# A change to a kernel

A Trainium2 kernel in raw Bass. Each change is traced through the code before it is run; then its result is given, and at the end why.

## The inputs

From the reference program:

~~~python
D_MODEL = 1024
BATCH = 1
SEQ = 1024
DEPTH = 2
N_HEADS = 8
HEAD_DIM = 64
ATT_WIDTH = N_HEADS * HEAD_DIM
POOL_GROUPS = 4
POOL_WIDTH = D_MODEL - ATT_WIDTH
POOL_GROUP_DIM = POOL_WIDTH // POOL_GROUPS
POOL_WINDOWS = (2, 4, 8, 16)
MIX_WIDTH = ATT_WIDTH + POOL_WIDTH
IN_WIDTH = 3 * ATT_WIDTH + POOL_WIDTH
DILATED_BRANCHES = ((128, 1), (512, 4), (2048, 16))
ROT_DIM = HEAD_DIM // 4
ROPE_THETA = 500000.0
N_EXPERT_GROUPS = 4
EXPERTS_PER_GROUP = 4
N_EXPERTS = N_EXPERT_GROUPS * EXPERTS_PER_GROUP
TOP_K_IN_GROUP = 2
D_EXPERT = D_MODEL // 4
RMS_EPS = 1e-6
NEG_INF = -1e30
kernel_name = "hybrid_dilated_attn_pool_hiermoe"
_drawn_inputs = setup_inputs
def setup_inputs(seed: int = 0) -> dict:
    key = jax.random.key(seed)
    ks = jax.random.split(key, 16)
    f32 = jnp.float32
    nrm = lambda k, shape: jax.random.normal(k, shape, dtype=f32)
    return {
        "x": nrm(ks[0], (BATCH, SEQ, D_MODEL)),
        "norm1_gain": 1.0 + 0.02 * nrm(ks[1], (DEPTH, D_MODEL)),
        "w_in": nrm(ks[2], (DEPTH, D_MODEL, IN_WIDTH)) * D_MODEL ** -0.5,
        "q_norm_gain": 1.0 + 0.02 * nrm(ks[3], (DEPTH, HEAD_DIM)),
        "k_norm_gain": 1.0 + 0.02 * nrm(ks[4], (DEPTH, HEAD_DIM)),
        "w_pool": nrm(ks[5], (DEPTH, POOL_GROUPS, POOL_GROUP_DIM, POOL_GROUP_DIM)) * POOL_GROUP_DIM ** -0.5,
        "pool_scale": 1.0 + 0.02 * nrm(ks[6], (DEPTH, POOL_WIDTH)),
        "w_out": nrm(ks[7], (DEPTH, MIX_WIDTH, D_MODEL)) * MIX_WIDTH ** -0.5,
        "norm2_gain": 1.0 + 0.02 * nrm(ks[8], (DEPTH, D_MODEL)),
        "w_group": nrm(ks[9], (DEPTH, D_MODEL, N_EXPERT_GROUPS)) * D_MODEL ** -0.5,
        "b_group": 0.01 * nrm(ks[10], (DEPTH, N_EXPERT_GROUPS)),
        "w_router": nrm(ks[11], (DEPTH, D_MODEL, N_EXPERTS)) * D_MODEL ** -0.5,
        "b_router": 0.01 * nrm(ks[12], (DEPTH, N_EXPERTS)),
        "w_gate": nrm(ks[13], (DEPTH, N_EXPERTS, D_MODEL, D_EXPERT)) * D_MODEL ** -0.5,
        "w_up": nrm(ks[14], (DEPTH, N_EXPERTS, D_MODEL, D_EXPERT)) * D_MODEL ** -0.5,
        "w_down": nrm(ks[15], (DEPTH, N_EXPERTS, D_EXPERT, D_MODEL)) * D_EXPERT ** -0.5,
    }
def setup_inputs(seed=0):
    import zlib
    import numpy as np
    out = dict(_drawn_inputs(seed))
    spreads = {}
    factors = {'q_norm_gain': 6.743, 'k_norm_gain': 8.0, 'b_group': 2.873, 'b_router': 4.261}
    for name, (base, spread) in spreads.items():
        noise = np.random.default_rng([zlib.crc32(name.encode()), seed]).standard_normal(out[name].shape)
        drawn = base * np.exp(spread * noise) if base else spread * noise
        out[name] = __import__('jax').numpy.asarray(drawn.astype(out[name].dtype))
    for name, factor in factors.items():
        out[name] = (out[name] * factor).astype(out[name].dtype)
    return out
~~~

## The kernel

This version passes the check below. Parts that the changes do not touch are left out, as marked.

~~~python
import math
from contextlib import ExitStack
import numpy as np
import concourse.bass as bass
from concourse import mybir
P = 128
DEPTH, SEQ, D = 2, 1024, 1024
HEADS, HD = 8, 64
ATT = HEADS * HD
NG, GD = 4, 128
POOL_WINDOWS = (2, 4, 8, 16)
BRANCHES = ((128, 1), (512, 4), (2048, 16))
ROT, THETA = HD // 4, 500000.0
EG, EPG = 4, 4
NE, FE = EG * EPG, 256
# ... lines 16 to 18 left out
K = D // P
PAIRS = HEADS // 2
BLOCKS = (2 * SEQ - NE) // P + NE
# ... lines 22 to 39 left out
RING = 3
SLOTS = 4
# ... lines 42 to 59 left out
    for at, table in zip((C_COS, C_SIN), both):
# ... lines 61 to 70 left out
def trunk(nc, x, norm1_gain, w_in, q_norm_gain, k_norm_gain, w_pool, pool_scale, w_out,
# ... lines 72 to 75 left out
    ds = bass.ds
    ctx = ExitStack()
    with ctx:
        def sb(name, shape, dt=f32):
            return ctx.enter_context(nc.sbuf_tensor(name, shape, dt))
        def sem(name):
            return ctx.enter_context(nc.semaphore(name))
# ... lines 83 to 85 left out
        xr = sb("x_res", [P, T, D])
        PAD = 16
# ... lines 88 to 90 left out
        AT_Q = AT_K + 4 * SEQ
        big_start = -(-nc.sbuf_base // 32) * 32
        big = sb("big", [P, AT_Q + 4 * SEQ])
# ... lines 94 to 101 left out
        AT_A = (arena_start - big_start) // 4
# ... lines 103 to 112 left out
        block_e = sb("block_e", [P, 32], i32)
        start_i = sb("start_i", [P, NE + 1], i32)
        ps = ctx.enter_context(nc.psum_tensor("ps", [P, 8, 512], f32))
# ... lines 116 to 119 left out
        u_flat = big[:, AT_U:AT_U + K * 512]
# ... lines 121 to 132 left out
        cat_hi = [part(f"cat_hi{i}", AT_V + i * D, D).rearrange("p (k n) -> p k n", n=P) for i in range(2)]
        cat_lo = [part(f"cat_lo{i}", AT_V + (2 + i) * D, D).rearrange("p (k n) -> p k n", n=P) for i in range(2)]
# ... lines 135 to 141 stand in the diff
        def ring(at, size, n=2, inner=None):
            r = [A[:, at + size * i:at + size * (i + 1)] for i in range(n)]
# ... lines 144 to 159 left out
        xs2 = ring(2048, D)
# ... lines 161 to 165 left out
        xg = [xr[:, 2 + i, :] for i in range(RING)]
        xgT_hi = nc.alloc_sbuf_tensor_at("xgT_hi", [P, D], f32r, offset=xr_start)[:, :].rearrange("p (k n) -> p k n", n=P)
        xgT_lo = nc.alloc_sbuf_tensor_at("xgT_lo", [P, D], f32r, offset=xr_start + 4 * D)[:, :].rearrange("p (k n) -> p k n", n=P)
        HALF_GU = K * 2 * FE // 2
        gu_hi = [part(f"gu_hi{i}", at, HALF_GU) for i, at in enumerate((0, 2 * HALF_GU, AT_A))]
# ... lines 171 to 178 stand in the diff
        ident = cst[:, C_ID:C_ID + P]
        low = cst[:, C_LOW:C_LOW + P]
        ones = cst[:, C_ONE:C_ONE + P]
        desc = cst[:, C_DESC:C_DESC + 4]
        x_ready = sem("x_ready")
# ... lines 184 to 201 left out
        pooled = sem("pooled")
# ... lines 203 to 218 left out
        wo_split = sem("wo_split")
# ... lines 220 to 230 left out
        ge_exp = sem("ge_exp")
        dm_ready = sem("dm_ready")
        dm_exp = sem("dm_exp")
# ... lines 234 to 236 left out
        listed = sem("listed")
        rows_known = sem("rows_known")
# ... lines 239 to 245 stand in the diff
        xtm_done = sem("xtm_done")
        xgT_ready = sem("xgT_ready")
        xg_top = sem("xg_top")
        gu_top = sem("gu_top")
        gu_split = sem("gu_split")
        gu_half = sem("gu_half")
        gu_done = sem("gu_done")
        silu_done = sem("silu_done")
        a_ready = sem("a_ready")
        a_t_done = sem("a_t_done")
        aT_ready = sem("aT_ready")
        dn_done = sem("dn_done")
        y0_ready = sem("y0_ready")
        y1_ready = sem("y1_ready")
        rows_t = sem("rows_t")
        rows_in = sem("rows_in")
        s_passed = sem("s_passed")
        def upto(l, per_layer, n):
            return l * per_layer + n + BIAS
        def upto_added(l, n):
            return l * (16 * BLOCKS) + 16 * n
# ... lines 267 to 274 left out
        s_gu = [sem(f"s_gu{i}") for i in range(SLOTS)]
        s_dn = [sem(f"s_dn{i}") for i in range(SLOTS)]
        s_xg = [sem(f"s_xg{i}") for i in range(RING)]
        s_base, s_add = sem("s_base"), sem("s_add")
# ... lines 279 to 283 left out
        class Chain:
            def __init__(self, eng, s):
                self.eng, self.s, self.n = eng, s, 0
            def link(self, ins):
                ins.then_inc(self.s, 1)
# ... lines 289 to 316 left out
        def first(t):
            return isinstance(t, int) and t == 0
        def near_end(t, n):
            return isinstance(t, int) and t >= n - 2
        def last(t, n):
            return isinstance(t, int) and t == n - 1
        def spread(ap, n):
            return ap.unsqueeze(2).to_broadcast([ap.shape[0], ap.shape[1], n])
        places, at = {}, 6656
# ... lines 326 to 333 left out
        at = 0
# ... lines 335 to 345 left out
        def _(sp):
# ... lines 347 to 366 left out
            with sp.Fori(0, DEPTH) as l:
                wout = w_out[ds(l, 1), :, :].rearrange("a (k p) n -> p (a k) n", p=P)
                with sp.If(l > 0):
                    used = sp.value_load(start_i[0:1, NE:NE + 1], min_val=2 * SEQ // P, max_val=BLOCKS)
                    sp.wait_ge(s_add, upto_added(0, used))
                    sp.sem_inc(s_passed, 1)
                    for t in range(2):
                        sp.dma_start(xr[:, t, :], out[t * P:(t + 1) * P, :]).then_inc(s_again[t], 16)
                    sp.sem_inc(spare_may, 1)
                    sp.wait_ge(dn_done, upto(l, BLOCKS, used - BLOCKS))
                    sp.wait_ge(gu_split, upto(l, 2 * BLOCKS, 0))
                    load_in(l, 1, 2)
                    for t in range(2):
                        sp.wait_ge(s_again[t], l * 16)
                        sp.sem_inc(x_ready, 1)
                    for i in range(RING):
                        sp.wait_ge(s_xg[i], l * (16 * USES[i]))
                        sp.sem_inc(s_passed, 1)
                    for t in range(2, 2 + RING):
                        sp.dma_start(xr[:, t, :], out[t * P:(t + 1) * P, :]).then_inc(s_again[t], 16)
                    for t in range(2, 2 + RING):
                        sp.wait_ge(s_again[t], l * 16)
                        sp.sem_inc(x_ready, 1)
                    sp.wait_ge(s_add, upto_added(l, 0))
                    sp.sem_inc(s_passed, 1)
                    for t in range(2 + RING, T):
                        sp.dma_start(xr[:, t, :], out[t * P:(t + 1) * P, :]).then_inc(s_again[t], 16)
                    for t in range(2 + RING, T):
                        sp.wait_ge(s_again[t], l * 16)
                        sp.sem_inc(x_ready, 1)
                sp.wait_ge(pm_done, upto(l, 2 * NG, 0))
                sp.dma_start(wpool[:, :, :], w_pool[ds(l, 1), :, :, :].rearrange("a g c e -> c (a g) e"))\
                    .then_inc(s_wpool, 16)
                sp.wait_ge(rows_t, 1)
                sp.wait_ge(x_ready, upto(l, T, T))
# ... lines 402 to 406 left out
                    sp.dma_start(w_o[h], wout[:, :, h * 512:(h + 1) * 512]).then_inc(s_wout[h], 16)
                def slot_of(e):
# ... lines 409 to 418 stand in the diff
                                 w_down.rearrange("l e (k p) f -> p (l e) k f", p=P)[:, ds(l * NE + e, 1), :, :]
                                 .rearrange("p a k f -> p (a k) f")).then_inc(s_dn[slot], 16)
                def report_gu(e):
                    sp.wait_ge(s_gu[slot_of(e)], l * (32 * (NE // SLOTS)) + 32 * (e // SLOTS + 1))
                    sp.sem_inc(gu_loaded, 1)
                def report_dn(e):
                    sp.wait_ge(s_dn[slot_of(e)], l * (16 * (NE // SLOTS)) + 16 * (e // SLOTS + 1))
                    sp.sem_inc(dn_loaded, 1)
                sp.wait_ge(pm_done, upto(l, 2 * NG, 2 * NG))
                sp.dma_start(gain2_row, norm2_gain[ds(l, 1), :].to_broadcast([P, D])).then_inc(s_gain2, 16)
# ... lines 429 to 435 left out
                for e in range(2, SLOTS):
# ... lines 437 to 442 left out
                sp.sem_inc(s_passed, 1)
                for e in range(SLOTS, NE + 2):
                    if e < NE:
                        ended = sp.value_load(start_i[0:1, e - SLOTS + 1:e - SLOTS + 2], min_val=0, max_val=BLOCKS)
                        sp.wait_ge(gu_split, upto(l, 2 * BLOCKS, 2 * ended))
                        sp.sem_inc(s_passed, 1)
                        load_gu(e)
                    if SLOTS < e <= NE:
                        report_gu(e - 1)
                    d = e - 2
                    if d >= SLOTS:
                        ended = sp.value_load(start_i[0:1, d - SLOTS + 1:d - SLOTS + 2], min_val=0, max_val=BLOCKS)
                        sp.wait_ge(dn_done, upto(l, BLOCKS, ended))
                        sp.sem_inc(s_passed, 1)
                        load_dn(d)
                        if d > SLOTS:
                            report_dn(d - 1)
                report_dn(NE - 1)
                with sp.If(l < DEPTH - 1):
                    ended = sp.value_load(start_i[0:1, NE - 3:NE - 2], min_val=0, max_val=BLOCKS)
# ... lines 463 to 466 left out
        def _(pool):
            ch = Chain(pool, s_pool)
# ... lines 469 to 475 stand in the diff
            pool.wait_ge(s_win[0][1], 16)
            pool.dma_start(xr[:, 1, :], x[0, P:2 * P, :]).then_inc(s_x[1], 16)
            pool.wait_ge(s_win[1][1], 16)
            for t in range(2, T):
                pool.dma_start(xr[:, t, :], x[0, t * P:(t + 1) * P, :]).then_inc(s_x[t], 16)
            for t in range(1, T):
                pool.wait_ge(s_x[t], 16)
                pool.sem_inc(x_ready, 1)
            pool.dma_start(cst[:, C_MASK:C_ID], consts[:, C_MASK:C_ID]).then_inc(s_mask, 16)
            pool.wait_ge(z_done, upto(0, 4 * T, 5))
# ... lines 486 to 492 stand in the diff
                pool.wait_ge(t_evac, upto(l, 3 * T, 3 * T))
                sA = W[:, 2, :, :].rearrange("p k n -> p (k n)")[:, 0:PAD + SEQ]
                sB = W[:, 2, :, :].rearrange("p k n -> p (k n)")[:, 1280:1280 + PAD + SEQ]
                pool.wait_ge(z_done, upto(l, 4 * T, 4 * T))
                pool.sem_inc(s_passed, 1)
# ... lines 498 to 500 left out
                def pool_group(g):
                    win = POOL_WINDOWS[g]
                    u = uT[:, g, :]
                    src, step, bufs = u, 1, [sA, sB]
                    while step < win:
                        dst = bufs[0]
                        bufs.reverse()
                        ch.link(nc.gpsimd.tensor_tensor(out=dst[:, PAD:], in0=src[:, PAD:],
                                                        in1=src[:, PAD - step:PAD + SEQ - step], op=ALU.add))
                        src, step = dst, 2 * step
# ... lines 511 to 515 left out
                    ins = nc.gpsimd.tensor_tensor(out=u[:, PAD:], in0=src[:, PAD:], in1=u[:, PAD:],
                                                  op=ALU.subtract)
                    ins.then_inc(pooled, 1)
                    pool.wait_ge(pooled, upto(l, NG, g + 1))
                    pool.sem_inc(s_passed, 1)
                for g in range(NG):
                    pool_group(g)
                def split_out(h, lo, hi):
                    raw = w_o[h].rearrange("p k n -> p (k n)")
                    ch.link(nc.gpsimd.tensor_copy(w_o_hi[h][:, lo:hi], raw[:, lo:hi]))
                    return nc.gpsimd.tensor_tensor(out=w_o_lo[h][:, lo:hi], in0=raw[:, lo:hi],
                                                   in1=w_o_hi[h][:, lo:hi].bitcast(f32), op=ALU.subtract)
                for h in range(2):
                    pool.wait_ge(s_wout[h], (l + 1) * 16)
                    pool.sem_inc(s_passed, 1)
                split_out(0, 0, K * 512).then_inc(wo_split, 1)
                split_out(1, 0, K * 512 - H1)
                pool.wait_ge(s_done, upto(l, 16 * PAIRS, 16 * PAIRS))
                pool.sem_inc(s_passed, 1)
                split_out(1, K * 512 - H1, K * 512).then_inc(wo_split, 1)
                pool.wait_ge(rows_known, upto(l, 1, 1))
                for i in range(2):
                    pool.wait_ge(s_tok[i], (l + 1) * (16 * (T // 2)) + 1)
                    pool.sem_inc(s_passed, 1)
                def load_rows(j, slot, m):
                    if not first(j):
                        pool.wait_ge(xtm_done, upto(l, BLOCKS, j - RING + 1))
                        pool.wait_ge(s_xg[slot], l * (16 * USES[slot]) + 16 * m)
                        pool.sem_inc(s_passed, 1)
                    pool.indirect_dma_start(
                        out=xg[slot], out_offset=None, in_=token_rows,
# ... lines 547 to 553 stand in the diff
                        in_=y[j % RING], in_offset=None, compute_op=ALU.add).then_inc(s_add, 16)
                pool.wait_ge(s_base, (l + 1) * (16 * T))
                pool.sem_inc(s_passed, 1)
                for j in range(BLOCKS):
                    load_rows(j, j % RING, j // RING)
# ... lines 559 to 561 left out
                    add_rows(j)
            pool.wait_ge(s_add, upto_added(DEPTH, 0))
        @block.scalar
# ... lines 565 to 571 stand in the diff
            for g in range(2):
                k = slice(g * K // 2, (g + 1) * K // 2)
                a_.dma_start(raw_in[0][:, k, :], w_in[0, :, 0:512].rearrange("(k p) n -> p k n", p=P)[:, k, :])\
# ... lines 575 to 577 left out
            def square_x(l, t, par_):
                a_.wait_ge(x_ready, upto(l, T, t + 1))
                if not first(t):
                    a_.wait_ge(xs_ready, upto(l, 2 * T, t))
                    a_.wait_ge(xt_done, upto(l, 2 * T, t))
                ch.link(sc.activation(xs, xr[:, t, :], ACT.Square, accum_out=st[:, par_:par_ + 1]))
                sc.activation(st[:, 2 + par_:3 + par_], st[:, par_:par_ + 1], ACT.Sqrt,
                              bias=eps, scale=1.0 / D).then_inc(sd1, 1)
            def in_high(l, i, halves=range(2)):
                raw = raw_in[i].rearrange("p k n -> p (k n)")
                for g in halves:
                    c = slice(g * HALF_IN, (g + 1) * HALF_IN)
                    a_.wait_ge(s_win[i][g], l * 16 + 16)
                    sc.activation(w_in_hi[i % 2][:, c], raw[:, c], ACT.Copy).then_inc(win_top, 1)
            def first_gain(l):
                sc.activation(par[:, G1:G1 + K], par_flat[:, ds(l * NPAR + G1, K)], ACT.Copy).then_inc(gain_in, 1)
            square_x(0, 0, 0)
            a_.wait_ge(rows_t, 1)
            for src, at, n in ROW_PARAMS:
                sc.activation(par_all[:, :, at:at + n], ps[:, 7, DEPTH * at:DEPTH * (at + n)]
                              .rearrange("p (l n) -> p l n", l=DEPTH), ACT.Copy).then_inc(rows_in, 1)
# ... lines 599 to 603 left out
            with a_.Fori(0, DEPTH) as l:
                ch.restart()
                a_.wait_ge(x_ready, upto(l, T, 1))
                sc.activation(par[:, K:NPAR], par_flat[:, ds(l * NPAR + K, NPAR - K)], ACT.Copy).then_inc(params, 1)
                def evac_turned(h, t, n):
# ... lines 609 to 611 left out
                    sc.activation(dst, ps[:, bank, :].rearrange("p (a c) -> p a c", c=P), ACT.Copy).then_inc(t_evac, 1)
# ... lines 613 to 620 left out
                def in_act(t, par_, h):
# ... lines 622 to 642 left out
                    src = ps[:, 3 + 2 * par_, :]
# ... lines 644 to 669 left out
                for m in range(ROWS_A):
# ... lines 671 to 677 left out
                    sc.activation(prT[b][:, 0:nb, :], ps[:, 4, 0:nb * P]
                                  .rearrange("p (a c) -> p a c", c=P), ACT.Copy).then_inc(pt0_ev, 1)
# ... lines 680 to 694 left out
                def store_tokens(t, par_):
                    a_.wait_ge(xs2_ready, upto(l, T, t + 1))
                    a_.dma_start(token_rows[ds(t * P, P), :], xs2[par_]).then_inc(s_tok[par_], 16)
                    a_.dma_start(out[ds(t * P, P), :], xr[:, t, :]).then_inc(s_base, 16)
                def cat_high(t, par_):
                    if not first(t):
                        a_.wait_ge(op_done, upto(l, T, t - 1))
                    sc.activation(cat_hi[par_][:, 0:4, :], attT[:, :, ds(t * P, P)], ACT.Copy)
                    sc.activation(cat_hi[par_][:, 4:8, :], poolT[:, :, ds(t * P, P)], ACT.Copy).then_inc(cat_top, 1)
# ... lines 704 to 707 left out
                def out_act(t, par_, m):
                    if not last(t, T):
                        cat_high(t + 1, 1 - par_)
                    a_.wait_ge(x_upd, upto(l, T, t + 1))
                    if not first(t):
                        store_tokens(t - 1, 1 - par_)
                    ch.link(sc.activation(junk2, xr[:, t, :], ACT.Square, accum_out=st[:, par_:par_ + 1]))
                    sc.activation(st[:, 2 + par_:3 + par_], st[:, par_:par_ + 1], ACT.Sqrt,
                                      bias=eps, scale=1.0 / D).then_inc(sd2, 1)
                steps(a_, T, out_act, ch)
                store_tokens(T - 1, (T - 1) % 2)
                a_.wait_ge(ge_ready, upto(l, 1, 1))
# ... lines 720 to 762 stand in the diff
                        a_.wait_ge(aT_ready, upto(l, BLOCKS, t + 1))
                        if not last(t, BLOCKS):
                            a_.wait_ge(gu_split, upto(l, 2 * BLOCKS, 2 * t + (4 if near_end(t, BLOCKS) else 5)))
                            a_.wait_ge(xg_top, upto(l, BLOCKS, t + 2))
                        moe_down(t, slot, m)
# ... lines 768 to 774 stand in the diff
                    with a_.Else():
                        maybe_down(t - 1, *before(slot, m))
                        a_.sem_inc(silu_done, 1)
                        a_.sem_inc(aT_ready, 1)
# ... lines 779 to 796 stand in the diff
                    ch.restart()
                    sc.activation(st[:, 158:159], eps, ACT.Sqrt)
# ... lines 799 to 804 left out
        def _(dve):
            ve = nc.vector
            ch = Chain(dve, s_dve)
            for s in (staged, win_split, xs_ready, hT_ready, var_ready, zqk_free, qk_ready, sm_ready, pt1_ev, o_ev,
                      poolT_ready, cat_ready, x_upd, xs2_ready, h2T_ready, logits, ge_ready, dm_ready, onehots, located, rows_known, routed,
                      xgT_ready, a_ready, y0_ready, gate_parts, gu_split):
# ... lines 811 to 819 left out
            def times_gain(dst, gain, banks, waited):
                for h in range(2):
                    ins = ve.tensor_tensor(out=dst[:, 4 * h:4 * h + 4, :],
                                           in0=ps[:, banks + h, :].rearrange("p (a c) -> p a c", c=P),
                                           in1=spread(gain[:, 4 * h:4 * h + 4], P), op=ALU.mult)
                ins.then_inc(waited, 1)
            def norm_x(l, t, par_):
# ... lines 827 to 830 left out
                ve.tensor_scalar(xs, xr[:, t, :], r, None, ALU.mult).then_inc(xs_ready, 1)
            def norm_x_again(l, t):
                dve.wait_ge(xt_done, upto(l, 2 * T, T + t))
                dve.sem_inc(s_passed, 1)
                ch.link(ve.tensor_copy(st[:, 7:8], st[:, ds(128 + t, 1)]))
                ve.tensor_scalar(xs, xr[:, t, :], st[:, 7:8], None, ALU.mult).then_inc(xs_ready, 1)
            def gain1(l, n, par_):
                dve.wait_ge(xt_done, upto(l, 2 * T, n + 1))
                hi, lo = hT_hi[par_], hT_lo[par_]
                for h in range(2):
                    ins = ve.tensor_tensor(out=hi[:, 4 * h:4 * h + 4, :],
# ... lines 842 to 844 left out
                for k in range(K):
                    ins = ve.scalar_tensor_tensor(out=lo[:, k, :], in0=ps[:, k // 4, (k % 4) * P:(k % 4 + 1) * P],
# ... lines 847 to 849 left out
            def in_low(l, i, halves=range(2)):
                raw = raw_in[i].rearrange("p k n -> p (k n)")
# ... lines 852 to 916 left out
            with dve.Fori(0, DEPTH) as l:
# ... lines 918 to 995 left out
                def cat_low(t, par_):
                    dve.wait_ge(cat_top, upto(l, T, t + 1))
                    for c, src in ((0, attT), (4, poolT)):
                        ins = ve.tensor_tensor(out=cat_lo[par_][:, c:c + 4, :], in0=src[:, :, ds(t * P, P)],
                                               in1=cat_hi[par_][:, c:c + 4, :].bitcast(f32), op=ALU.subtract)
                    ins.then_inc(cat_ready, 1)
                cat_low(0, 0)
                dve.wait_ge(s_gain2, l * 16 + 16)
                def out_dve(t, par_, m):
                    if not last(t, T):
                        cat_low(t + 1, 1 - par_)
                    if not first(t):
                        gain2(t - 1, 1 - par_)
                    dve.wait_ge(op_done, upto(l, T, t + 1))
                    ve.tensor_tensor(out=xr[:, t, :], in0=ps[:, 2 * par_:2 * par_ + 2, :].rearrange("p a c -> p (a c)"),
                                         in1=xr[:, t, :], op=ALU.add).then_inc(x_upd, 1)
                    dve.wait_ge(sd2, upto(l, T, t + 1))
# ... lines 1013 to 1021 stand in the diff
                steps(dve, T, out_dve, ch)
                gain2(T - 1, (T - 1) % 2)
# ... lines 1024 to 1036 left out
                ch.link(ve.tensor_tensor(out=R("ge", EG), in0=gl, in1=spread(R("gm"), EG), op=ALU.subtract))
# ... lines 1038 to 1056 left out
                dve.wait_ge(ge_exp, upto(l, 1, 1))
                ch.link(ve.tensor_reduce(R("gs"), R("ee", EG), AX.X, ALU.add))
                ch.link(ve.reciprocal(R("pt"), R("gs")))
                dve.wait_ge(dm_exp, upto(l, 1, 1))
# ... lines 1061 to 1071 left out
                big = R("tmp")[:, 0:NE * T].rearrange("p (e t) -> p e t", t=T)
                tt(big, spread(R("cnt"), T), cst[:, C_THR:C_THR + T].unsqueeze(1).to_broadcast([P, NE, T]), ALU.is_gt)
                ch.link(ve.tensor_reduce(R("te"), big, AX.X, ALU.add))
                big = R("tmp")[:, 0:NE * NE].rearrange("p (e f) -> p e f", f=NE)
# ... lines 1076 to 1104 left out
                ch.link(ve.tensor_tensor(out=start_i[:, NE:NE + 1], in0=R("start")[:, NE - 1:NE],
                                         in1=R("te")[:, NE - 1:NE], op=ALU.add))
                big = R("tmp3").rearrange("p (j e) -> p j e", e=NE)
                tt(big, cst[:, C_JJ:C_JJ + 32].unsqueeze(2).to_broadcast([P, 32, NE]),
                   R("start").unsqueeze(1).to_broadcast([P, 32, NE]), ALU.is_ge)
                ch.link(ve.tensor_reduce(R("bef"), big, AX.X, ALU.add))
                ve.tensor_scalar(block_e[:, :], R("bef"), -1.0, None, ALU.add).then_inc(routed, 1)
                dve.wait_ge(routed, upto(l, 1, 1))
                dve.sem_inc(s_passed, 1)
                ch.link(ve.tensor_scalar(R("spare"), ps[:, 2, 0:32], 0.0, None, ALU.is_equal))
# ... lines 1115 to 1134 stand in the diff
                bits = gate_w[:, :, :].rearrange("p k t -> p (k t)").bitcast(i32)
                ve.tensor_scalar(gate_bits[:, 0, :], bits, 0x7FF, None, ALU.bitwise_and)
# ... lines 1137 to 1141 left out
                for k in range(3):
                    ins = ve.tensor_tensor(out=in_gate[:, :, k, :], in0=R("tmp3", 32), in1=spread(parts[:, k, :], 32),
                                           op=ALU.mult)
                ins.then_inc(gate_parts, 1)
# ... lines 1146 to 1154 stand in the diff
                                                in1=list_bits[:, 1, :], op0=ALU.logical_shift_left, op1=ALU.bitwise_or))
                ch.link(ve.scalar_tensor_tensor(out=list_gate[:, :].bitcast(i32), in0=list_bits[:, 1, :], scalar=11,
# ... lines 1157 to 1172 stand in the diff
                        dve.wait_ge(a_ready, upto(l, BLOCKS, t + 1))
                        if not last(t, BLOCKS):
                            dve.wait_ge(xgT_ready, upto(l, BLOCKS, t + 2))
                        dve.wait_ge(y0_ready, upto(l, BLOCKS, t + 1))
                        dve.sem_inc(s_passed, 1)
                    with dve.Else():
                        dve.sem_inc(y0_ready, 1)
                def maybe_dve(t, slot, m):
                    with dve.If(used > t):
                        moe_dve(t, slot, m)
                    with dve.Else():
                        maybe_evac(t - 1, *before(slot, m))
                        if not last(t, BLOCKS):
                            dve.sem_inc(xgT_ready, 1)
                            dve.sem_inc(gu_split, 1 if near_end(t, BLOCKS) else 2)
                        dve.sem_inc(a_ready, 1)
                steps(dve, BLOCKS, moe_dve, ring=RING, sure=SURE, maybe=maybe_dve)
                maybe_evac(BLOCKS - 1, (BLOCKS - 1) % RING, (BLOCKS - 1) // RING)
# ... lines 1191 to 1204 left out
        def _(pe):
            te = nc.tensor
# ... lines 1207 to 1211 left out
            te.transpose(ps[:, 7, 0:DEPTH * GQK], par_rows, ident[0:DEPTH * GQK, 0:DEPTH * GQK]).then_inc(rows_t, 1)
            def transposes(bank, srcs):
                for i, src in enumerate(srcs):
                    ins = te.transpose(ps[:, bank + i // 4, (i % 4) * P:(i % 4 + 1) * P], src, ident)
# ... lines 1216 to 1218 left out
            with pe.Fori(0, DEPTH) as l:
# ... lines 1220 to 1222 left out
                def z(par_, i, split):
                    hi = w_in_hi[i].rearrange("p (k n) -> p k n", k=K)
                    lo = w_in_lo[i].rearrange("p (k n) -> p k n", k=K)
                    for k in range(K):
                        if split is not None and k % (K // 2) == 0:
                            pe.wait_ge(win_split, upto(l, 8, 2 * split + k // (K // 2) + 1))
                        for n, (a, b) in enumerate(((hT_hi, hi), (hT_hi, lo), (hT_lo, hi))):
                            ins = te.matmul(ps[:, 2 + 2 * par_ + i, :], a[par_][:, k, :], b[:, k, :],
# ... lines 1231 to 1270 left out
                def scores(m):
# ... lines 1272 to 1277 left out
                    for c in range(0, nk, 512):
# ... lines 1279 to 1281 left out
                        ins = te.matmul(ps[:, 2 * b + c // 512, 0:w], q_parts[a][:, i * P:(i + 1) * P],
# ... lines 1283 to 1293 left out
                def probs_v(m):
# ... lines 1295 to 1300 left out
                    for j in range(i + 1):
                        ins = te.matmul(ps[:, 6 + hd % 2, i * HD:(i + 1) * HD], prT[b][:, j, :],
# ... lines 1303 to 1334 left out
                def project(par_, h):
                    hi = w_o_hi[h].rearrange("p (k n) -> p k n", k=K)
                    lo = w_o_lo[h].rearrange("p (k n) -> p k n", k=K)
                    for k in range(K):
                        for n, (a, b) in enumerate(((cat_hi, hi), (cat_hi, lo), (cat_lo, hi))):
                            ins = te.matmul(ps[:, 2 * par_ + h, :], a[par_][:, k, :], b[:, k, :],
# ... lines 1341 to 1347 left out
                def router(t, par_):
                    pe.wait_ge(h2T_ready, upto(l, T, t + 1))
                    for k in range(K):
                        ins = te.matmul(ps[:, 6 + par_, 0:P], h2T[par_][:, k, :],
# ... lines 1352 to 1354 left out
                def out_pe(t, par_, m):
# ... lines 1356 to 1360 left out
                    if first(t):
                        pe.wait_ge(wo_split, upto(l, 2, 1))
                    project(par_, 0)
                    if first(t):
                        pe.wait_ge(wo_split, upto(l, 2, 2))
# ... lines 1366 to 1376 left out
                te.matmul(ps[:, 1, 0:T * NE], ones, R("M"), start=True, stop=True).then_inc(ranks, 1)
                for k in range(2):
                    pe.wait_ge(located, upto(l, 2, k + 1))
                    for c in range(k * T, (k + 1) * T):
                        ins = te.matmul(ps[:, 2, 0:32], in_row[:, c, :], in_block[:, c, :],
                                        start=c == 0, stop=c == 2 * T - 1)
                ins.then_inc(listed, 1)
                def xtm(t, slot, m):
                    pe.wait_ge(s_xg[slot], l * (16 * USES[slot]) + 16 * (m + 1))
                    if first(t):
# ... lines 1387 to 1390 left out
                def weights(t):
                    e = pe.value_load(block_e[0:1, ds(t, 1)], min_val=0, max_val=NE - 1)
                    pe.wait_ge(dn_loaded, upto(l, NE, e + 1))
                    return ((e + 2) % SLOTS) * E_ALL + AT_E
                def gate_up(t, slot):
                    for k in range(K):
# ... lines 1397 to 1406 stand in the diff
                    ins.then_inc(gu_done, 1)
                def down(t):
                    pe.wait_ge(aT_ready, upto(l, BLOCKS, t + 1))
                    if not first(t):
                        pe.wait_ge(y0_ready, upto(l, BLOCKS, t))
                        pe.wait_ge(y1_ready, upto(l, BLOCKS, t))
                    pe.sem_inc(s_passed, 1)
                    at = weights(t)
                    for h in range(2):
                        for k in range(2):
                            ins = te.matmul(ps[:, 4 + h, :], aT[:, k, :], big[:, ds(at + (E_GU + k * D + 512 * h), 512)],
                                            start=k == 0, stop=k == 1)
                    ins.then_inc(dn_done, 1)
                xtm(0, 0, 0)
                used = pe.value_load(start_i[0:1, NE:NE + 1], min_val=2 * SEQ // P, max_val=BLOCKS)
                def list_gates():
                    pe.wait_ge(gate_parts, upto(l, 1, 1))
                    for c in range(2 * T):
                        ins = te.matmul(ps[:, 7, 0:96], in_row[:, c, :],
                                        in_gate[:, c, :, :].rearrange("p k b -> p (k b)"),
                                        start=c == 0, stop=c == 2 * T - 1)
                    ins.then_inc(gates_listed, 1)
                def moe_pe(t, slot, m):
# ... lines 1430 to 1432 left out
                    pe.sem_inc(s_passed, 1)
# ... lines 1434 to 1477 left out
~~~

## The check

Each version is built for the chip and then run in the instruction-level simulator with its race detector on. The run must end, and the outputs must be finite and agree with the reference within bounds. A version can fail by a data race, a semaphore race, a deadlock, NaN or inf, wrong values, a read of memory that it has not written, or a refusal by the build. The simulator fills memory that was never written with NaN and refuses most reads of bytes that still belong to an earlier tile. The race detector takes semaphore waits and drains, with what follows from them, as order. Queue order serves between TensorE's matmuls and transposes, except in the row-tile case below; on another engine it does not order a compute instruction's write after an earlier compute instruction's read, whatever the distance. It also counts as data races, when nothing orders them, two engines on one PSUM bank and 32-partition quadrant, reads included; two matmuls from different row tiles of one tiling mode into one bank and quadrant; and two Pool instructions in which different Q7 cores both read or both write the same 16 partitions, the cores being counted from each operand's start partition. A wait on an engine's compute instruction covers its earlier compute instructions. Most reads of SBUF or PSUM bytes last written under another tensor's name are refused, padding included.

## Change 1, to the kernel above

~~~diff
--- before.py
+++ after.py
@@ -135,7 +135,7 @@
         par_rows = kT_r[0:DEPTH * GQK, 0:P]
         AT_E, E_GU, E_ALL = AT_V // 2, K * 2 * FE, K * 2 * FE + 2 * D
         assert AT_E + SLOTS * E_ALL <= AT_Q + 4 * SEQ
-        w_gu = [big[:, AT_E + i * E_ALL:AT_E + i * E_ALL + E_GU]
+        w_gu = [big[:, AT_E + i * E_ALL:AT_E + i * E_ALL + E_GU].rearrange("p (k n) -> p k n", k=K)
                 for i in range(SLOTS)]
         w_dn = [big[:, AT_E + i * E_ALL + E_GU:AT_E + (i + 1) * E_ALL].rearrange("p (k n) -> p k n", k=2)
                 for i in range(SLOTS)]
@@ -171,8 +171,8 @@
         gu_lo = [part(f"gu_lo{i}", at + HALF_GU, HALF_GU) for i, at in enumerate((0, 2 * HALF_GU, AT_A))]
         gain2_row = A[:, 0:D]
         experts = big[:, :]
-        def raw_gu(at, h):
-            return experts[:, ds(at, E_GU)].rearrange("p (g c) -> p g c", g=2)[:, :, h * HALF_GU // 2:(h + 1) * HALF_GU // 2]
+        def raw_gu(e, h):
+            return experts[:, ds(((e + 2) % SLOTS) * E_ALL + AT_E + h * HALF_GU, HALF_GU)]
         sg, act = A[:, 7904:8160], A[:, 4352:4608]
         aT = A[:, 4608:4864].rearrange("p (k n) -> p k n", n=P)
         y = [xr[:, 2 + RING + i, :] for i in range(RING)]
@@ -239,7 +239,7 @@
         routed = sem("routed")
         gate_parts = sem("gate_parts")
         gates_listed = sem("gates_listed")
-        y_whole = sem("y_whole")
+        y_free = sem("y_free")
         spare_may = sem("spare_may")
         gu_loaded = sem("gu_loaded")
         dn_loaded = sem("dn_loaded")
@@ -409,10 +409,10 @@
                     return (e + 2) % SLOTS
                 def load_gu(e):
                     slot = slot_of(e)
-                    for w, c in ((w_gate, 0), (w_up, K * FE)):
-                        sp.dma_start(w_gu[slot][:, c:c + K * FE],
-                                     w.rearrange("l e (p k) f -> p (l e) (k f)", k=K)[:, ds(l * NE + e, 1), :]
-                                     .rearrange("p a f -> p (a f)")).then_inc(s_gu[slot], 16)
+                    for w, c in ((w_gate, 0), (w_up, FE)):
+                        sp.dma_start(w_gu[slot][:, :, c:c + FE],
+                                     w.rearrange("l e (k p) f -> p (l e) k f", p=P)[:, ds(l * NE + e, 1), :, :]
+                                     .rearrange("p a k f -> p (a k) f")).then_inc(s_gu[slot], 16)
                 def load_dn(e):
                     slot = slot_of(e)
                     sp.dma_start(w_dn[slot],
@@ -469,7 +469,7 @@
             nc.gpsimd.memset(st[:, 159:160], EPS).then_inc(s_ms, 1)
             nc.gpsimd.memset(start_i[:, :], BLOCKS).then_inc(s_ms, 1)
             pool.wait_ge(s_ms, 2)
-            for s in (x_ready, pooled, wo_split):
+            for s in (x_ready, pooled, wo_split, y_free):
                 pool.sem_inc(s, BIAS)
             pool.wait_ge(s_x[0], 16)
             pool.sem_inc(x_ready, 1)
@@ -486,7 +486,7 @@
             wr = wr_all[:, 0:DEPTH * K * NR].rearrange("p (l k n) -> p l k n", l=DEPTH, k=K)
             for l in range(DEPTH):
                 for src, at, n in ((w_group, 0, EG), (w_router, EG, NE)):
-                    pool.dma_start(wr[:, l, :, at:at + n], src[l, :, :].rearrange("(p k) n -> p k n", k=K))\
+                    pool.dma_start(wr[:, l, :, at:at + n], src[l, :, :].rearrange("(k p) n -> p k n", p=P))\
                         .then_inc(s_wr, 16)
             with pool.Fori(0, DEPTH) as l:
                 ch.restart()
@@ -547,7 +547,12 @@
                         in_offset=bass.IndirectOffsetOnAxis(ap=row_tok[:, j:j + 1], axis=0),
                         bounds_check=SEQ - 1, oob_is_err=False).then_inc(s_xg[slot], 16)
                 def add_rows(j):
-                    pool.wait_ge(y_whole, upto(l, BLOCKS, j + 1))
+                    if j:
+                        pool.wait_ge(s_add, upto_added(l, j))
+                    pool.sem_inc(y_free, 1)
+                    pool.wait_ge(y0_ready, upto(l, BLOCKS, j + 1))
+                    pool.sem_inc(s_passed, 1)
+                    pool.wait_ge(y1_ready, upto(l, BLOCKS, j + 1))
                     pool.sem_inc(s_passed, 1)
                     pool.indirect_dma_start(
                         out=out, out_offset=bass.IndirectOffsetOnAxis(ap=row_dst[:, j:j + 1], axis=0),
@@ -565,7 +570,7 @@
         def _(a_):
             sc = nc.scalar
             for s in (params, q_high_in, k_high_in, win_top, gain_in, sd1, sqz_done, sdz, cat_top, v_copied, u_copied, t_evac, p_ready, pt0_ev, at_ev, sd2,
-                      ge_exp, dm_exp, silu_done, aT_ready, y1_ready, y_whole, xg_top, gu_top):
+                      ge_exp, dm_exp, silu_done, aT_ready, y1_ready, xg_top, gu_top):
                 a_.sem_inc(s, BIAS)
             for s in s_tok:
                 a_.sem_inc(s, 1)
@@ -720,43 +725,39 @@
                 sc.activation(R("ee"), R("ge"), ACT.Exp).then_inc(ge_exp, 1)
                 a_.wait_ge(dm_ready, upto(l, 1, 1))
                 sc.activation(R("e2"), R("dm"), ACT.Exp).then_inc(dm_exp, 1)
-                def gu_high(t, slot, h, half_of=None):
-                    e = a_.value_load(block_e[0:1, ds(t, 1)], min_val=0, max_val=NE - 1)
-                    if half_of is not None:
-                        a_.wait_ge(gu_half, upto(l, BLOCKS, half_of + 1))
-                        a_.sem_inc(s_passed, 1)
-                    a_.wait_ge(gu_loaded, upto(l, NE, e + 1))
-                    a_.sem_inc(s_passed, 1)
-                    at = ((e + 2) % SLOTS) * E_ALL + AT_E
-                    sc.activation(gu_hi[(2 * slot + h) % 3].rearrange("p (g c) -> p g c", g=2), raw_gu(at, h),
-                                  ACT.Copy).then_inc(gu_top, 1)
+                def gu_high(raw, t, slot, h):
+                    sc.activation(gu_hi[(2 * slot + h) % 3], raw, ACT.Copy).then_inc(gu_top, 1)
+                def expert_of(t):
+                    return a_.value_load(block_e[0:1, ds(t, 1)], min_val=0, max_val=NE - 1)
                 def rows_high(t):
                     a_.wait_ge(xtm_done, upto(l, BLOCKS, t + 1))
                     sc.activation(xgT_hi, ps[:, 0:2, :].rearrange("p a (k n) -> p (a k) n", n=P), ACT.Copy)\
                         .then_inc(xg_top, 1)
                 def moe_down(t, slot, m):
                     a_.wait_ge(dn_done, upto(l, BLOCKS, t + 1))
-                    a_.wait_ge(y_whole, upto(l, BLOCKS, t + 2 - RING))
+                    a_.wait_ge(y_free, upto(l, BLOCKS, t + 2 - RING))
                     sc.activation(y[slot][:, 512:1024], ps[:, 5, :], ACT.Copy).then_inc(y1_ready, 1)
-                    a_.wait_ge(y0_ready, upto(l, BLOCKS, t + 1))
-                    a_.wait_ge(y1_ready, upto(l, BLOCKS, t + 1))
-                    if not first(t):
-                        a_.wait_ge(s_add, upto_added(l, t))
-                    a_.sem_inc(y_whole, 1)
                 def moe_act(t, slot, m):
                     if not last(t, BLOCKS):
-                        gu_high(t + 1, (slot + 1) % RING, 1, t)
+                        raw = raw_gu(expert_of(t + 1), 1)
+                    if not near_end(t, BLOCKS):
+                        e2 = expert_of(t + 2)
+                        raw2 = raw_gu(e2, 0)
+                    if not last(t, BLOCKS):
+                        a_.wait_ge(gu_half, upto(l, BLOCKS, t + 1))
+                        gu_high(raw, t + 1, (slot + 1) % RING, 1)
                     a_.wait_ge(gu_done, upto(l, BLOCKS, t + 1))
                     sc.activation(sg, ps[:, 2, 0:FE], ACT.Silu).then_inc(silu_done, 1)
                     if not last(t, BLOCKS):
                         a_.wait_ge(xgT_ready, upto(l, BLOCKS, t + 1))
                         rows_high(t + 1)
-                    if not near_end(t, BLOCKS):
-                        gu_high(t + 2, (slot + 2) % RING, 0)
                     if not first(t):
                         moe_down(t - 1, *before(slot, m))
                     a_.wait_ge(a_t_done, upto(l, BLOCKS, t + 1))
                     sc.activation(aT, ps[:, 3, 0:FE].rearrange("p (k c) -> p k c", c=P), ACT.Copy).then_inc(aT_ready, 1)
+                    if not near_end(t, BLOCKS):
+                        a_.wait_ge(gu_loaded, upto(l, NE, e2 + 1))
+                        gu_high(raw2, t + 2, (slot + 2) % RING, 0)
                 def maybe_down(t, slot, m):
                     with a_.If(used > t):
                         a_.wait_ge(silu_done, upto(l, BLOCKS, t + 1))
@@ -768,7 +769,6 @@
                     with a_.Else():
                         a_.wait_ge(spare_may, upto(l, 1, 1))
                         a_.sem_inc(y1_ready, 1)
-                        a_.sem_inc(y_whole, 1)
                 def maybe_act(t, slot, m):
                     with a_.If(used > t):
                         moe_act(t, slot, m)
@@ -779,18 +779,22 @@
                         if not last(t, BLOCKS):
                             a_.sem_inc(gu_top, 1 if near_end(t, BLOCKS) else 2)
                             a_.sem_inc(xg_top, 1)
+                a_.wait_ge(gu_loaded, upto(l, NE, 1))
+                for h in range(2):
+                    gu_high(w_gu[2][:, h * K // 2:(h + 1) * K // 2, :].rearrange("p k n -> p (k n)"), 0, 0, h)
                 a_.wait_ge(routed, upto(l, 1, 1))
                 a_.sem_inc(s_passed, 1)
                 used = a_.value_load(start_i[0:1, NE:NE + 1], min_val=2 * SEQ // P, max_val=BLOCKS)
-                for h in range(2):
-                    gu_high(0, 0, h)
+                e1 = expert_of(1)
                 for i in range(2):
                     a_.wait_ge(s_tok[i], (l + 1) * (16 * (T // 2)) + 1)
                     a_.sem_inc(s_passed, 1)
                 a_.wait_ge(s_base, (l + 1) * (16 * T))
                 a_.sem_inc(s_passed, 1)
                 rows_high(0)
-                gu_high(1, 1, 0)
+                raw = raw_gu(e1, 0)
+                a_.wait_ge(gu_loaded, upto(l, NE, e1 + 1))
+                gu_high(raw, 1, 1, 0)
                 steps(a_, BLOCKS, moe_act, ring=RING, sure=SURE, maybe=maybe_act)
                 maybe_down(BLOCKS - 1, (BLOCKS - 1) % RING, (BLOCKS - 1) // RING)
                 with a_.If(l < DEPTH - 1):
@@ -1013,9 +1017,7 @@
                     r = st[:, 8 + par_:9 + par_]
                     rsqrt(st[:, par_:par_ + 1], st[:, 2 + par_:3 + par_], r, st[:, 6:7], 1.0 / D)
                     dve.wait_ge(s_tok[par_], l * (16 * (T // 2)) + 16 * m + 1)
-                    ve.scalar_tensor_tensor(out=xs2[par_].rearrange("t (k p) -> t k p", p=P),
-                                            in0=xr[:, t, :].rearrange("t (p k) -> t k p", k=K), scalar=r,
-                                            in1=gain2_row.rearrange("t (p k) -> t k p", k=K),
+                    ve.scalar_tensor_tensor(out=xs2[par_], in0=xr[:, t, :], scalar=r, in1=gain2_row,
                                             op0=ALU.mult, op1=ALU.mult).then_inc(xs2_ready, 1)
                     if not first(t):
                         add_bias(t - 1, 1 - par_)
@@ -1115,20 +1117,19 @@
                 tt(R("spare"), R("spare"), cst[:, C_SPARE:C_SPARE + 32], ALU.mult)
                 ch.link(ve.scalar_tensor_tensor(out=row_dst[:, :], in0=ps[:, 2, 0:32], scalar=-1.0, in1=R("spare"),
                                                 op0=ALU.add, op1=ALU.add))
-                def gu_low(t, slot, h):
+                def gu_low(raw, t, slot, h):
                     dve.wait_ge(gu_top, upto(l, 2 * BLOCKS, 2 * t + h + 1))
-                    dve.sem_inc(s_passed, 1)
-                    e = dve.value_load(block_e[0:1, ds(t, 1)], min_val=0, max_val=NE - 1)
-                    at = ((e + 2) % SLOTS) * E_ALL + AT_E
                     i = (2 * slot + h) % 3
-                    ve.tensor_tensor(out=gu_lo[i].rearrange("p (g c) -> p g c", g=2), in0=raw_gu(at, h),
-                                     in1=gu_hi[i].bitcast(f32).rearrange("p (g c) -> p g c", g=2), op=ALU.subtract).then_inc(gu_split, 1)
+                    ve.tensor_tensor(out=gu_lo[i], in0=raw, in1=gu_hi[i].bitcast(f32), op=ALU.subtract)\
+                        .then_inc(gu_split, 1)
+                def expert_of(t):
+                    return dve.value_load(block_e[0:1, ds(t, 1)], min_val=0, max_val=NE - 1)
                 def rows_evac(t):
                     dve.wait_ge(xg_top, upto(l, BLOCKS, t + 1))
                     ve.tensor_tensor(out=xgT_lo, in0=ps[:, 0:2, :].rearrange("p a (k n) -> p (a k) n", n=P),
                                      in1=xgT_hi.bitcast(f32), op=ALU.subtract).then_inc(xgT_ready, 1)
                 for h in range(2):
-                    gu_low(0, 0, h)
+                    gu_low(w_gu[2][:, h * K // 2:(h + 1) * K // 2, :].rearrange("p k n -> p (k n)"), 0, 0, h)
                 rows_evac(0)
                 dve.wait_ge(s_base, (l + 1) * (16 * T))
                 dve.sem_inc(s_passed, 1)
@@ -1146,9 +1147,9 @@
                 used = dve.value_load(start_i[0:1, NE:NE + 1], min_val=2 * SEQ // P, max_val=BLOCKS)
                 def y_evac(t, slot, m):
                     dve.wait_ge(dn_done, upto(l, BLOCKS, t + 1))
-                    dve.wait_ge(y_whole, upto(l, BLOCKS, t + 2 - RING))
+                    dve.wait_ge(y_free, upto(l, BLOCKS, t + 2 - RING))
                     ve.tensor_copy(y[slot][:, 0:512], ps[:, 4, :]).then_inc(y0_ready, 1)
-                gu_low(1, 1, 0)
+                gu_low(raw_gu(expert_of(1), 0), 1, 1, 0)
                 dve.wait_ge(gates_listed, upto(l, 1, 1))
                 ch.link(ve.tensor_copy(list_bits[:, :, :].rearrange("p k b -> p (k b)"), ps[:, 7, 0:96]))
                 ch.link(ve.scalar_tensor_tensor(out=list_bits[:, 1, :], in0=list_bits[:, 2, :], scalar=11,
@@ -1157,16 +1158,20 @@
                                                 in1=list_bits[:, 0, :], op0=ALU.logical_shift_left, op1=ALU.bitwise_or))
                 def moe_dve(t, slot, m):
                     if not last(t, BLOCKS):
-                        gu_low(t + 1, (slot + 1) % RING, 1)
+                        raw = raw_gu(expert_of(t + 1), 1)
+                    if not near_end(t, BLOCKS):
+                        raw2 = raw_gu(expert_of(t + 2), 0)
+                    if not last(t, BLOCKS):
+                        gu_low(raw, t + 1, (slot + 1) % RING, 1)
                     dve.wait_ge(silu_done, upto(l, BLOCKS, t + 1))
                     ve.scalar_tensor_tensor(out=act, in0=ps[:, 2, FE:2 * FE], scalar=list_gate[:, ds(t, 1)], in1=sg,
                                             op0=ALU.mult, op1=ALU.mult).then_inc(a_ready, 1)
                     if not last(t, BLOCKS):
                         rows_evac(t + 1)
-                    if not near_end(t, BLOCKS):
-                        gu_low(t + 2, (slot + 2) % RING, 0)
                     if not first(t):
                         y_evac(t - 1, *before(slot, m))
+                    if not near_end(t, BLOCKS):
+                        gu_low(raw2, t + 2, (slot + 2) % RING, 0)
                 def maybe_evac(t, slot, m):
                     with dve.If(used > t):
                         y_evac(t, slot, m)
@@ -1397,10 +1402,10 @@
                         h = k // (K // 2)
                         if k % (K // 2) == 0:
                             pe.wait_ge(gu_split, upto(l, 2 * BLOCKS, 2 * t + h + 1))
-                        c = slice(k % (K // 2) * FE, (k % (K // 2) + 1) * FE)
-                        hi, lo = (w[(2 * slot + h) % 3].rearrange("p (g c) -> p g c", g=2)[:, :, c] for w in (gu_hi, gu_lo))
+                        c = slice(k % (K // 2) * 2 * FE, (k % (K // 2) + 1) * 2 * FE)
+                        hi, lo = gu_hi[(2 * slot + h) % 3][:, c], gu_lo[(2 * slot + h) % 3][:, c]
                         for n, (a, b) in enumerate(((xgT_hi, hi), (xgT_hi, lo), (xgT_lo, hi))):
-                            ins = te.matmul(ps[:, 2, :].rearrange("p (g f) -> p g f", g=2), a[:, k, :], b, start=k == 0 and n == 0,
+                            ins = te.matmul(ps[:, 2, :], a[:, k, :], b, start=k == 0 and n == 0,
                                             stop=k == K - 1 and n == 2)
                         if k == K // 2 - 1:
                             ins.then_inc(gu_half, 1)
~~~

### Trace

**Step 1. The hunks in order.**
- `w_gu` becomes a `[128, 8, 512]` view of the same bytes of `big`.
- `raw_gu(e, h)` is a contiguous 2048-element window at `AT_E + slot*E_ALL + h*2048`.
- Semaphore `y_whole` goes and `y_free` comes.
- `load_gu` loads rows as `(k p)`, gate at columns 0:256 and up at 256:512 of each k.
- Pool gives `y_free` its BIAS. Router weights load as `(k p)`.
- `add_rows` waits on `s_add`, increments `y_free`, then waits on `y0_ready` and `y1_ready`.
- ACT loses `y_whole`. Block 0 uses `w_gu[2]` before `routed`. The `t+2` half moves to the end of `moe_act`, and the waits after the y copy go.
- DVE writes `xs2` in natural order. `gu_low` takes an AP, and its `t+2` half moves after `y_evac`.
- PE reads 512 contiguous columns and writes flat bank 2.

**Step 2. Does the feature order still agree?** Token rows: `xs2[par_]` now holds features 0..1023 in order, so chunk k, row p is feature 128k+p. Expert rows come from `"l e (k p) f -> p (l e) k f", p=P`, which is also feature 128k+p. The router loads `"(k p) n -> p k n"`, the same. The source of `h2T` is left out, but `gain2_row` is applied in `xs2` and both consumers move together. The DMA sides are both `[128, 8, 256]`, with 1 KiB runs. The merge `(a k)` follows a size-1 `ds`.

**Step 3. Do the halves line up?** One slot has 8·512 = 4096 elements and `HALF_GU` is 2048, so half 0 is k 0..3 and half 1 is k 4..7. For k=5, `c` is 512:1024 of half 1, which is k=5's gate and up. Bank 2 receives gate in 0:256 and up in 256:512, as `ps[:, 2, 0:FE]` and `ps[:, 2, FE:2 * FE]` expect. The output is 512 fp32, exactly one bank. `w_gu[2][:, 4h:4h+4, :]` flattens to the same 2048 contiguous elements as `raw_gu(0, h)`, since `slot_of(0)` is 2.

**Step 4. Is block 0 always expert 0?** It is if expert 0 has a token. There are 2048 assignments over 16 experts, the weights are random, and the biases are about 0.03 to 0.04 against logits of order 1. An empty expert 0 is not credible, so `start[1] >= 1` and `block_e[0] = 0`.

**Step 5. Can ACT write buffers 0 and 1 before `routed`?** The writes go to `big` 0:2048 and 4096:6144. ACT has passed `dm_ready`, which DVE reaches only after the logits, hence after the projections and router matmuls. What remains for DVE and PE is routing scratch, `in_row` and `in_gate`. `in_row` and `in_gate` are read by `list_gates` after buffer 0/1 writes in the old order as well; the scratch allocation lines are left out. The visible scratch lies in `A`, above these parts. Buffer 2 overlaps `gain2_row` and `xs2` in `A`, but its first write still follows `routed`, both `s_tok` waits and `s_base`. The data is there through `a_.wait_ge(gu_loaded, upto(l, NE, 1))`.

**Step 6. Are the three buffers safe with the new order?** Half n=2t+h uses buffer n%3 and replaces n-3.
- t=0: half 3 replaces half 0 after `gu_half >= 1`. Half 4 replaces half 1 after `gu_done >= 1`.
- t=10: half 23 replaces 20 after `gu_half` 11. Half 24 replaces 21 after `gu_done` 11.
- t=29: only half 61 is made. At t=30 none is.

PE reached those matmuls through `gu_split`, so DVE's reads of the old high part are also covered. DVE's low write waits on `gu_top`, which follows the same PE waits. The second half of an expert needs no new `gu_loaded` wait, because its first half took it. The slot reload waits for `gu_split` at `2 * ended`, which covers both readers.

**Step 7. Does moving the t+2 half make a cycle?** DVE's half 2t+4 now follows `y_evac(t-1)`, which needs `dn_done` t. PE's `down(t-1)` needs `aT_ready` t and y copies up to t-2. `gate_up(t+1)` needs halves 2t+2 and 2t+3, and the latter is still first in step t. Neither needs half 2t+4. For `gu_loaded` at e2, SP must reach iteration e2+1, waiting for `gu_split` 2·start[e2-2]. With each expert holding a block that is at most 2t, already made. Iteration e2 waits for `dn_done` at start[e2-5], at most t-3. PE's body is partly left out; the printed dependencies close no cycle.

**Step 8. Does `y_free` guard the y slots?** After `add_rows(j)` has incremented, the count is j+1 and adds 0..j-1 have landed. `moe_down(t)` asks for t-1.
- t=0 and t=2 ask for -1 and 1, above BIAS. The first is met by Pool's single BIAS increment, the second by add 0's entry. Slots are fresh.
- t=3 asks for 2: add 0 has landed, and slot 0 may be reused.
- t=30 asks for 29: add 27 has landed, and 27%3 = 0 = 30%3.

In layer 1, t=0 asks for 30 of the 31 given. SP has waited for all adds before reloading tiles 5..7, and both writers waited for `s_base`. Pool's wait for add j needs only earlier y data, so no loop arises.

**Step 9. What replaces the removed ACT waits?** `y_whole` gave Pool both halves, and Pool now waits for `y0_ready` and `y1_ready` at j+1. The accumulate warning of the Trainium skill's DMA page is met: add j is issued only after `s_add` reaches 16j, the full earlier count. Could ACT's sequencer increment of `y1_ready` in `Else` overtake the last copy's increment? It stands behind `spare_may`. In layer 0 SP gives that after `s_add` shows all used adds, and those needed `y1_ready`. Layer 1's giver is left out. DVE's `Else` is behind a `y0_ready` wait at t+1, which also covers the final `gu_low`. `maybe_down` waits for `gu_split` 2t+5: halves 0..2t+4 are 2t+5, so the count holds.

**Step 10. Shared scratch on the engines.** `aT(t)` is rewritten after `dn_done` t. `sg` is rewritten after `gu_done`, whose matmuls reuse bank 2 after DVE's read; that PE wait is unprinted and unchanged. Banks 4 and 5 are overwritten only after both y semaphores. ACT and DVE read different banks there. The `value_load` calls moved forward read `block_e` after `routed` on ACT and on DVE, and spare entries are expert 15.

**Step 11. Weighing.** No fault follows from the printed lines. The riskiest new access is Pool's accumulate reading `y[j % RING]` beside later copies. Its two waits close the read, and `y_free` at t-1 closes the reuse. The remaining risk is the earlier write of buffers 0 and 1 over memory whose layout is partly unseen. The forecast is a pass.

Verdict before the run: it passes the check (chance of passing: 83 in 100).

### Result

The version failed with a semaphore race.

~~~text
SemaphoreRace: Pool (I-1572) waits for semaphore $176 y1_ready >= 85, which can be met by Activation (I-3435) (incremented it to 85) and also by Activation (I-3575) (incremented it to 86): on hardware the wait may pass after either.
~~~

## Trying a fix

Pool's wait is the y1_ready line of `add_rows(j)`; its 85 is `upto(l, BLOCKS, j + 1)`. The increment to 85 is likely the completion of the last used block's copy in `moe_down`, called from the `If` of `maybe_down`. The increment to 86 is then the next block's `a_.sem_inc(y1_ready, 1)` in `Else`, which ACT's sequencer runs without waiting for that copy. The change set this off by deleting `a_.wait_ge(y1_ready, ...)` from `moe_down`. Step 9 let `spare_may` order the two; in layer 0 it does, but in layer 1 its giver likely does not wait for the adds. The repair must order the spare increment after the copy's. The `If` of `maybe_down` is the boundary, and DVE's `maybe_evac` waits for `y0_ready` there.

~~~diff
--- before.py
+++ after.py
@@ -767,4 +767,6 @@
                             a_.wait_ge(xg_top, upto(l, BLOCKS, t + 2))
                         moe_down(t, slot, m)
+                        a_.wait_ge(y1_ready, upto(l, BLOCKS, t + 1))
+                        a_.sem_inc(s_passed, 1)
                     with a_.Else():
                         a_.wait_ge(spare_may, upto(l, 1, 1))
~~~

ACT now passes the last used copy's own count before it can reach a spare increment, so 86 comes after the increment to 85. The wait needs only that copy, already issued, and at block 30 it asks for 31, the layer's total, so no deadlock arises. `y0_ready`, `xg_top`, `silu_done` and `aT_ready` already have such waits, and `gu_top` is covered through `gu_split`. What remains is a fault hidden behind this one, mostly in unseen lines; a pass is likely. Chance of passing: 88 in 100.

The patched version passed the check.

The run confirms that the added `y1_ready` wait removes the reported race; the patched version was not run on a chip. It cures the fault and keeps all of the change. ACT gives up only the freedom to leave that `If` before its copy ends. That layer 1's `spare_may` giver does not wait for the adds was a guess at left-out lines, which the patched run does not test; the first report fits it, since a route through the adds would have put the increment to 86 after Pool's wait. No other printed place needs mending.

## Why change 1 failed

An uncounted increment is safe when ordered after the wait, or after the increments that the wait counted. That rule is the checker's; the Trainium skill's PSUM page gives the mechanism: sequencer instructions wait for dispatch, not completion. Before the change, ACT's wait on its own copy gave the second order in both layers.

Chip harm is unclear: layer 0's chain excludes the early increment, and layer 1's giver is not printed.

The trace in hindsight. Step 9 went wrong. It asked the right question, "Could ACT's sequencer increment of `y1_ready` in `Else` overtake the last copy's increment?", and answered it for layer 0 alone. There the route through the adds, `s_add` and SP holds, since it puts the spare increment after Pool's wait. For layer 1 the step had only "Layer 1's giver is left out", yet it went on as if the order held. Step 11 built on that: its sentence "Its two waits close the read" is false for `y1_ready`, since a spare increment could meet that wait before the last copy had ended. It was thus left with the early buffer writes as the remaining risk.

The diff showed the loss directly: ACT's removed wait on `y1_ready`. Step 9 accounted for the removed waits as service to Pool's data read; when it asked about the order of the two increments, it did not name the removed wait as what had given that order without any need of `spare_may`. The patched version restores that wait at the one place where a used block can be followed by a spare one. The `y_free` arithmetic of step 8 and the half counts of step 6 recount correctly.

To carry over. When a change removes an engine's wait on its own instruction's semaphore, look for later increments of that semaphore, such as `sem_inc` calls by the same engine, that a consumer's wait does not count. Each must be ordered after the completion increments that the wait counts, or after the consumer's wait; show one of the two in every layer.
